# A change to a kernel

A Trainium2 kernel in raw Bass. Each change is traced through the code before it is run; then its result is given, and at the end why.

## The inputs

From the reference program:

~~~python
D_MODEL = 1024
BATCH = 1
SEQ = 256
DEPTH = 2
N_MIXERS = 2
N_POOL_LAYERS = (DEPTH + 1) // 2
N_GDN_LAYERS = DEPTH // 2
PLE_DIM = 256
D_FF = 4 * D_MODEL
POOL_WINDOWS = (2, 4, 8, 16)
N_POOL_GROUPS = len(POOL_WINDOWS)
POOL_GROUP = D_MODEL // N_POOL_GROUPS
GDN_HEADS = 8
GDN_HEAD_DIM = 128
GDN_KEY_DIM = GDN_HEADS * GDN_HEAD_DIM
GDN_VAL_DIM = GDN_HEADS * GDN_HEAD_DIM
GDN_CONV_DIM = 2 * GDN_KEY_DIM + GDN_VAL_DIM
GDN_IN_DIM = GDN_CONV_DIM + GDN_VAL_DIM + 2 * GDN_HEADS
CONV_WIDTH = 4
CHUNK = 64
DEEPNORM_ALPHA = (2.0 * DEPTH) ** 0.25
DEEPNORM_BETA = (8.0 * DEPTH) ** -0.25
LN_EPS = 1e-5
RMS_EPS = 1e-6
L2_EPS = 1e-6
DEPTH_2 = 1
HEAD_DIM = 64
N_NSA_HEADS = 8
N_NSA_KV = 2
NSA_GROUP = N_NSA_HEADS // N_NSA_KV
N_FOX_HEADS = 8
D_NSA = N_NSA_HEADS * HEAD_DIM
D_FOX = N_FOX_HEADS * HEAD_DIM
D_MIX = D_NSA + D_FOX
D_KV = N_NSA_KV * HEAD_DIM
D_PROJ = D_NSA + 6 * D_KV + 3 * N_NSA_HEADS + 3 * D_FOX + N_FOX_HEADS
CMP_BLOCK = 32
CMP_STRIDE = 16
TOP_K = 4
def setup_inputs(seed=0):
    out = dict(first_inputs(seed))
    for name, value in second_inputs(seed + 1).items():
        if name != "x":
            out[name + "_2"] = value
    return out
def setup_inputs(seed=0):
    import zlib
    import numpy as np
    out = dict(_drawn_inputs(seed))
    spreads = {}
    factors = {'gdn_norm_w': 4.139,
     'ple_gate_b': 6.258,
     'pe_cmp_k_2': 5.227,
     'b_router_2': 2.832,
     'b_up_2': 8.0,
     'b_down_2': 8.0,
     'ln_ple_2': 139.926,
     'ln_f_2': 22.457}
    for name, (base, spread) in spreads.items():
        noise = np.random.default_rng([zlib.crc32(name.encode()), seed]).standard_normal(out[name].shape)
        drawn = base * np.exp(spread * noise) if base else spread * noise
        out[name] = __import__('jax').numpy.asarray(drawn.astype(out[name].dtype))
    for name, factor in factors.items():
        out[name] = (out[name] * factor).astype(out[name].dtype)
    return out
~~~

## The kernel

This version passes the check below. Parts that the changes do not touch are left out, as marked.

~~~python
from contextlib import ExitStack
import numpy as np
import concourse.bass as bass
from concourse import mybir
F32 = mybir.dt.float32
F32R = mybir.dt.float32r
I32 = mybir.dt.int32
ALU = mybir.AluOpType
ACT = mybir.ActivationFunctionType
AX = mybir.AxisListType
P = 128
SEQ = 256
TILES = SEQ // P
D = 1024
KT = D // P
HEADS = 8
DFF = 4096
STEP = 512
# ... lines 19 to 32 left out
PASSES = 4
BIG = 1e30
# ... lines 35 to 46 stand in the diff
        "cmp_part_psum", "cmp_hid_psum", "fox_rows1_psum", "cmp_kv_psum", "fox_rows0_psum", "cmp_score_psum", "cmp_pT_psum", "cmp_o_psum", "router_psum",
        "router_rank_psum", "router_wT_psum", "router_ids_psum", "router_sorted_psum",
# ... lines 49 to 58 stand in the diff
        "cmp_part", "cmp_hv4", "att_kf", "cmp_kcc", "cmp_vblk", "fox_bias", "cmp_diff", "cmp_prob", "cmp_pT", "cmp_o",
        "router_top", "router_chosen", "router_rank", "router_weight", "router_perm", "router_wT", "router_ids",
        "router_sorted",
# ... lines 62 to 69 stand in the diff
def shape_tables():
    p = np.arange(P)[:, None]
    c = np.arange(P)[None, :]
    t = {}
    t["ident"] = (p == c)
# ... lines 75 to 94 left out
    bias = np.where(ok, -d, 0.0).reshape(P, 1, 2, 1, 16) * slopes.reshape(1, 2, 1, 4, 1)
    valid = np.broadcast_to(ok.reshape(P, 1, 2, 1, 16), bias.shape)
    t["cmp_bias"] = np.where(valid, bias, -BIG).reshape(P, -1)
# ... lines 98 to 131 left out
    at, where = 0, {}
# ... lines 133 to 160 left out
    for n, (c0, cn) in enumerate(ATT_COLS):
# ... lines 162 to 230 left out
def build(nc, places, tokens, weights, experts, rows, expert_b, b_down, ple_in, small, tables, bands, parts, heads_rows, out):
    with ExitStack() as ctx:
# ... lines 233 to 235 left out
        def sem(name):
            if name not in sems:
                sems[name] = ctx.enter_context(nc.semaphore(name))
            return sems[name]
# ... lines 240 to 258 left out
        ps = ctx.enter_context(nc.psum_tensor("ps", [P, 4, 1024], F32))
# ... lines 260 to 265 left out
        ident, ones, upto = table("ident"), table("ones"), table("upto")
# ... lines 267 to 275 left out
        def view(flat, shape):
            if len(shape) == 1:
                return flat
            names = "abcd"[:len(shape)]
            return flat.rearrange(f"p ({' '.join(names)}) -> p {' '.join(names)}", **{n: s for n, s in zip(names, shape)})
# ... lines 281 to 287 left out
        def fill(sp, name, slot, after=None, count=0, width=UNIT):
# ... lines 289 to 314 left out
        def flag_up(name):
            e = next(e for e in FLAGS if name in FLAGS[e])
            assert FLAGS[e][flags_up[e]] == name, (name, FLAGS[e][flags_up[e]])
            flags_up[e] += 1
            return sem(f"{e}_flags")
        def flag(name):
            e = next(e for e in FLAGS if name in FLAGS[e])
            return sem(f"{e}_flags"), FLAGS[e].index(name) + 1
        chained = {"v": 0, "a": 0}
        def link(eng, ins, which="v"):
            chained[which] += 1
            ins.then_inc(sem("chain_" + which), 1)
            eng.wait_ge(sem("chain_" + which), chained[which])
        V, A, G, T = nc.vector, nc.scalar, nc.gpsimd, nc.tensor
# ... lines 329 to 346 left out
            sp.dma_start(tab[:, later_at:eps_at], tables[:, later_at:eps_at]).then_inc(sem("small_loaded"), 16)
            sp.dma_start(par[:], small).then_inc(sem("small_loaded"), 16)
# ... lines 349 to 355 left out
        def v_layer_norm(v, tag, produce, gain, bias, meanwhile=None):
# ... lines 357 to 374 left out
            v.sem_inc(sem("row_used"), 1 if bias in EARLY else 2)
        def a_layer_norm(a, tag, t):
            a.wait_ge(sem(f"norm_var{t}"), count(LAYER_NORMS, tag))
            A.activation(std[:, t:t + 1], mv[:, t, 1:2], ACT.Sqrt, bias=eps(EPS5)).then_inc(sem(f"norm_std{t}"), 1)
# ... lines 379 to 387 left out
        def a_rms_norm(a, tag, t, ready=None, least=0):
# ... lines 389 to 391 left out
            A.activation(std[:, t:t + 1], mv[:, t, 1:2], ACT.Sqrt, bias=eps(EPS6), scale=1.0 / D).then_inc(sem(f"norm_std{t}"), 1)
        def pe_keep_running(bank_, columns):
            for n in range(columns // 256):
                T.matmul(bank_[:, 0:256], ident, tab[:, 0:256], start=True, stop=True, skip_group_check=True)
        def pe_transpose(pe, t, src, ready, least, pair=None, idle=None):
# ... lines 397 to 522 left out
        MLP_CHUNKS, MLP_BUFFERS, MLP_SPLIT_SLOT = 8 * MLP_STEPS, 4, 4
        GDN_UNITS, GDN_FIRST = 8, MLP_CHUNKS
# ... lines 525 to 534 left out
        def sp_mlp(sp, layer):
            ups = weights[places["unit"][f"mlp{layer}_up0"]:places["unit"][f"mlp{layer}_up0"] + 2 * MLP_STEPS]
            ups = ups.rearrange("(i j m) p n -> i j m p n", j=2, m=2)
            with sp.Fori(0, MLP_STEPS // 2 - 1) as i:
                for j in range(2):
                    sp.wait_ge(sem("part_low"), CHUNKS_BEFORE[layer] + 16 * i + 8 * j + 4)
                    sp.dma_start(ring[:, 2 * j, :], ups[i + 1, j, 0]).then_inc(unit_full[2 * j], 16)
                    sp.wait_ge(sem("part_low"), CHUNKS_BEFORE[layer] + 16 * i + 8 * j + 12)
# ... lines 543 to 552 left out
        def pe_mlp(pe, layer):
            mlp_base[layer] = taken[:4]
            base = CHUNKS_BEFORE[layer]
            def weights_of(g, buffer):
                pe.wait_ge(sem("part_low"), base + g + 1)
# ... lines 558 to 614 left out
        def v_part_low(v, chunk, raw, buffer):
            v.wait_ge(sem("part_high"), chunk + 1)
            high, low = split_buffer(MLP_SPLIT_SLOT, buffer)
            V.tensor_tensor(low, raw, high, ALU.subtract).then_inc(sem("part_low"), 1)
# ... lines 619 to 658 left out
        def a_part_high(a, chunk, raw, buffer):
            if not isinstance(chunk, int) or chunk >= MLP_BUFFERS:
                a.wait_ge(sem("part_used"), chunk - MLP_BUFFERS + 1)
            A.copy(split_buffer(MLP_SPLIT_SLOT, buffer)[0], raw).then_inc(sem("part_high"), 1)
# ... lines 663 to 701 left out
        qkvT = scratch(0, 24, SEQ)
# ... lines 703 to 705 left out
        beta, g_in, g_log, g_abs, g_dec, gc, exp_gc, bg, g_ea = (
# ... lines 707 to 710 left out
        slot01 = ring[:, 0:2, :].rearrange("p a b -> p (a b)")
        slot23 = ring[:, 2:4, :].rearrange("p a b -> p (a b)")
        def heads16(flat):
            return flat.rearrange("p (h t c) -> p h t c", h=HEADS, t=TILES)
        LT, TI, TT, PR = (slot01[:, 2048 * n:2048 * (n + 1)] for n in range(4))
        spread_beta, spread_gate, spread_k, spread_q = LT, TI, TT, PR
        DEC, QKT, VB = (slot23[:, 2048 * n:2048 * (n + 1)] for n in range(3))
        LT, KBG, KD = slot23[:, 6144:8192], LT[:, 0:1024], LT[:, 1024:2048]
# ... lines 719 to 727 left out
        NEAR = 4
        def tile_of(flat, t):
            return heads16(flat)[:, :, t, :]
# ... lines 731 to 734 left out
        def half(flat, g):
            return flat[:, 1024 * g:1024 * (g + 1)]
# ... lines 737 to 742 left out
        def gdn_chunk(n, c):
            return GDN_FIRST + 4 * (n - 1) + c
        def gdn_raw(n, c):
            return ring[:, n % 4, c * CHUNK:(c + 1) * CHUNK]
        def pe_gdn_in(pe):
            def parts(n, c):
                pe.wait_ge(sem("part_low"), gdn_chunk(n, c) + 1)
# ... lines 750 to 762 left out
            pe.wait_ge(sem("small_loaded"), 32)
# ... lines 764 to 768 left out
            m.then_inc(flag_up("gdn_ba_psum"), 1)
            pe.wait_ge(sem("gdn_x_low"), TILES)
            for n in range(1, 6):
                if n == 3:
# ... lines 773 to 778 left out
                    m.then_inc(flag_up("gdn_rows_psum"), 1)
# ... lines 780 to 822 left out
        def sp_gdn_rows_out(sp):
            sp.wait_ge(sem("gdn_rows"), 2)
            sp.dma_start(heads_rows[0:2].rearrange("n (h c) -> h n c", h=HEADS), rowsT.rearrange("p n t c -> p n (t c)"))\
              .then_inc(sem("gdn_rows_kept"), 16)
        def sp_gdn_spread(sp, n, to, done="gdn_spread"):
            sp.dma_start(to, heads_rows[n:n + 1, :].to_broadcast((P, HEADS * SEQ))).then_inc(sem(done), 16)
        def sp_gdn_rows_in(sp):
            sp.wait_ge(sem("gdn_rows_kept"), 16)
            sp.wait_ge(sem("part_low"), gdn_chunk(4, 3) + 1)
            sp_gdn_spread(sp, 0, spread_gate)
            sp_gdn_spread(sp, 1, spread_beta)
        def sp_gdn_norms(sp):
            for i, n in enumerate((1, 0)):
                sp.wait_ge(sem("gdn_rnorm"), i + 1)
                for row_ in range(2):
                    to = heads_rows[2 + n, 4 * SEQ * row_:4 * SEQ * (row_ + 1)].rearrange("(j c) -> j c", j=4)
                    sp.dma_start(to, root[row_:row_ + 97:32, n, :]).then_inc(sem("gdn_rows_kept"), 16)
            sp.wait_ge(sem("part_low"), gdn_chunk(5, 3) + 1)
            sp.wait_ge(sem("gdn_rows_kept"), 16 + 4 * 16)
# ... lines 842 to 844 left out
        def a_gdn_in(a):
# ... lines 846 to 855 left out
            a.wait_ge(sem("small_loaded"), 32)
# ... lines 857 to 862 left out
            A.activation(g_log, g_abs, ACT.Ln, bias=eps(ONE)).then_inc(flag_up("gdn_log"), 1)
            def taps(n):
                if n == 0:
                    a.wait_ge(sem("gdn_in_psum"), 1)
                else:
                    a.wait_ge(sem("part_used"), gdn_chunk(n + 1, 0))
                for b in range(4):
                    m = A.activation(qkvT[:, 4 * n + b, :], ps[:, n % 4, b * SEQ:(b + 1) * SEQ], ACT.Copy,
                                     scale=conv_w[:, 4 * n + b, 3:4])
                m.then_inc(sem("gdn_tap"), 1)
            def silu(n):
                a.wait_ge(sem("gdn_conv"), n + 1)
                A.activation(qkvT[:, 4 * n:4 * n + 4, :], qkvT[:, 4 * n:4 * n + 4, :], ACT.Silu).then_inc(sem("gdn_qkv"), 1)
            def roots():
                for i, n in enumerate((1, 0)):
                    a.wait_ge(sem("gdn_sum_psum"), i + 1)
                    A.activation(root[:, n, :], ps[:, 0, 512 * n:512 * n + SEQ], ACT.Sqrt, bias=eps(EPS6 if n else EPS6_128),
                                 scale=1.0 if n else float(P)).then_inc(sem("gdn_root"), 1)
            for n in range(6):
# ... lines 882 to 886 left out
                if n == 2:
                    a.wait_ge(sem("gdn_rows"), 1)
                    A.activation(exp_gc, gc, ACT.Exp).then_inc(flag_up("gdn_exp_gc"), 1)
# ... lines 890 to 896 left out
            for half_ in (1, 0):
                a.wait_ge(sem("gdn_diff"), 2 - half_)
                A.activation(half(DEC, half_), half(DEC, half_), ACT.Exp).then_inc(sem("gdn_exp"), 1)
            a.wait_ge(sem("part_used"), gdn_chunk(GDN_UNITS, 0))
            A.activation(z_silu, ps[:, 2:4, :], ACT.Silu).then_inc(flag_up("gdn_z"), 1)
        def v_gdn_in(v):
# ... lines 903 to 911 left out
            v.wait_ge(sem("small_loaded"), 32)
            link(v, V.tensor_scalar(neg_upto, upto, -1.0, BIG, ALU.add, ALU.mult))
            v.wait_ge(*flag("gdn_ba_psum"))
# ... lines 915 to 924 left out
            for n in range(6):
# ... lines 926 to 935 left out
                if n == 1:
                    v.wait_ge(*flag("gdn_rows_psum"))
# ... lines 938 to 945 left out
            V.tensor_tensor(bg, beta, exp_gc, ALU.mult).then_inc(flag_up("gdn_bg"), 1)
        def pe_gdn_inverse(pe):
            def far(t, name, lhs, rhs):
                for h in range(HEADS):
                    out_ = ps[:, 2 + t, h * P:(h + 1) * P]
                    if rhs is None:
                        m = T.transpose(out_, lhs[:, h, t * P:(t + 1) * P], ident)
                    else:
                        m = T.matmul(out_, lhs[:, h, t * P:(t + 1) * P], rhs[:, h, t * P:(t + 1) * P], start=True, stop=True)
                m.then_inc(flag_up(f"gdn_{name}{t}_psum"), 1)
# ... lines 956 to 969 left out
            def T_products(l):
                for t in range(TILES):
                    pe.wait_ge(*flag(f"gdn_TT{l - 1}_{t}"))
                    pe.wait_ge(*flag(f"gdn_P{l}_{t}"))
                    near_product(l, "T", t, near_TT, near_P)
            pe.wait_ge(sem("gdn_conv"), 6)
            pe.wait_ge(sem("gdn_root"), 2)
            pe.wait_ge(sem("gdn_unit"), 2)
            for t in range(TILES):
# ... lines 979 to 982 left out
                                     skip_group_check=True)
# ... lines 984 to 1010 stand in the diff
                    for j in (0, 2):
                        m = T.matmul(near_psum(0, t)[quarters[j + 1], 32 * h:32 * h + 32],
# ... lines 1013 to 1020 stand in the diff
                for h in range(HEADS):
                    at = slice(32 * h, 32 * h + 32)
                    T.matmul(near_psum(1, t)[quarters[1], at], near_TT[quarters[1], t, at], near_P[quarters[1], t, at],
                             start=True, stop=True, skip_group_check=True)
                    for j in (0, 2):
# ... lines 1026 to 1033 stand in the diff
                    at = slice(64 * h, 64 * h + 64)
                    m = T.matmul(ps[high, 0, 512 * t + 64 * h:512 * t + 64 * h + 64], system(LT, h, t)[low, high], mid_T[low, t, at],
                                 start=True, stop=True, skip_group_check=True)
                m.then_inc(flag_up(f"gdn_P6_{t}_psum"), 1)
            pe.wait_ge(*flag("gdn_diag_low"))
# ... lines 1039 to 1046 left out
        def a_gdn_inverse(a):
            def copy_P(l):
                for t in range(TILES):
                    a.wait_ge(*flag(f"gdn_P{l}_{t}_psum"))
                    A.copy(near_P[:, t, :], near_psum(0, t)).then_inc(flag_up(f"gdn_P{l}_{t}"), 1)
            def scaled_v(t):
                a.wait_ge(*flag(f"gdn_v{t}_psum"))
                for h in range(HEADS):
# ... lines 1055 to 1076 stand in the diff
                    m = A.copy(heads16(TT)[rows_, :, :, rows_].rearrange("p h t c -> p t h c"),
                               near_TT[rows_, :, :].rearrange("p t (h c) -> p t h c", h=HEADS))
                m.then_inc(flag_up(f"gdn_diag_{name}"), 1)
        def v_gdn_inverse(v):
            v.wait_ge(sem("gdn_spread"), 32)
            for half_ in (1, 0):
                for h in range(4 * half_, 4 * half_ + 4):
                    for t in range(TILES):
                        m = V.scalar_tensor_tensor(out=system(DEC, h, t), in0=system(spread_gate, h, t), scalar=gc[:, h, t:t + 1],
# ... lines 1086 to 1089 left out
            for half_ in (1, 0):
                blocks = qkvT[:, 8 + 4 * half_:12 + 4 * half_, :].rearrange("p a b -> p (a b)")
                V.tensor_tensor(blocks, blocks, half(spread_k, half_), ALU.mult).then_inc(sem("gdn_unit"), 1)
            v.wait_ge(sem("gdn_exp"), 2)
            by_tile = lambda flat, j: heads16(flat)[32 * j:32 * j + 32, :, :, 32 * j:32 * j + 32].rearrange("p h t c -> p t h c")
            for j in range(4):
                m = V.tensor_tensor(near[32 * j:32 * j + 32, :, :].rearrange("p t (h c) -> p t h c", h=HEADS), by_tile(DEC, j),
                                    by_tile(spread_beta, j), ALU.mult)
            m.then_inc(flag_up("gdn_near_decay"), 1)
            masks = [repeat(table(f"level{l}"), HEADS) for l in range(5)]
            ones32 = repeat(eye32, HEADS)
# ... lines 1101 to 1108 stand in the diff
                v.wait_ge(*flag(f"gdn_QK{t}_psum"))
                V.tensor_tensor(tile_of(QKT, t), tile_of(DEC, t), heads8(ps[:, 2 + t, :]), ALU.mult)                 .then_inc(flag_up(f"gdn_QKT{t}"), 1)
# ... lines 1111 to 1114 left out
            for t in range(TILES):
                v.wait_ge(*flag(f"gdn_near{t}"))
                masked(0, t)
# ... lines 1118 to 1120 left out
            for t in range(TILES):
# ... lines 1122 to 1127 stand in the diff
                    v.wait_ge(*flag(f"gdn_T{l}_{t}_psum"))
                    V.tensor_tensor(near_T[:, t, :], near_T[:, t, :], near_psum(1, t), ALU.subtract).then_inc(flag_up(f"gdn_T{l}_{t}"), 1)
# ... lines 1130 to 1145 stand in the diff
            for t in range(TILES):
                negated(tile_of(TT, t)[0:32, :, 32:64], slice(0, 32), t, 32)
                negated(tile_of(TT, t)[64:96, :, 96:128], slice(64, 96), t, 32).then_inc(flag_up(f"gdn_TT5_{t}"), 1)
# ... lines 1149 to 1151 left out
            for t in range(TILES):
                v.wait_ge(*flag(f"gdn_T6_{t}_psum"))
                negated(tile_of(TT, t)[0:64, :, 64:128], slice(0, 64), t, 64).then_inc(flag_up(f"gdn_TT6_{t}"), 1)
            whole_QK(1)
# ... lines 1156 to 1178 stand in the diff
            pe.wait_ge(*flag("gdn_diag_high"))
# ... lines 1180 to 1184 left out
            for h in range(HEADS):
                m = T.matmul(head(ps[:, 1, :], h), head(KBG, h), system(TT, h, 1), start=True, stop=True)
            m.then_inc(flag_up("gdn_wT_psum"), 1)
            pe.wait_ge(*flag("gdn_u0"))
# ... lines 1189 to 1196 left out
            pe.wait_ge(*flag("gdn_state"))
# ... lines 1198 to 1202 left out
            for h in range(HEADS):
                m = T.matmul(head(ps[:, 1, :], h), qkvT[:, h, P:SEQ], head(STATE, h), start=True, stop=True)
            m.then_inc(flag_up("gdn_os_psum"), 1)
            pe.wait_ge(*flag("gdn_vnew"))
# ... lines 1207 to 1209 left out
        def a_gdn_out(a):
            a_load_table(a, ACT.Sqrt)
            a.wait_ge(*flag("gdn_u0_psum"))
            A.copy(U0, ps[:, 0, :]).then_inc(flag_up("gdn_u0"), 1)
            a.wait_ge(*flag("gdn_state_psum"))
            A.copy(STATE, ps[:, 2, :]).then_inc(flag_up("gdn_state"), 1)
            def root(t):
                a.wait_ge(sem("gdn_o_sum"), t + 1)
                part = rms16[:, HEADS * t:HEADS * (t + 1)]
                A.activation(part, part, ACT.Sqrt, bias=eps(EPS6), scale=1.0 / P).then_inc(sem("gdn_o_root"), 1)
# ... lines 1220 to 1223 left out
            A.copy(VNEW, ps[:, 3, :]).then_inc(flag_up("gdn_vnew"), 1)
# ... lines 1225 to 1228 left out
        def v_gdn_out(v):
# ... lines 1230 to 1234 left out
            def square_sum(t):
                v.wait_ge(sem("gdn_o_square"), t + 1)
                V.tensor_reduce(rms16[:, HEADS * t:HEADS * (t + 1)], pre[:, t, :].rearrange("p (h c) -> p h c", c=P), AX.X, ALU.add)\
                 .then_inc(sem("gdn_o_sum"), 1)
            def normed(t):
                v.wait_ge(sem("gdn_o_root"), t + 1)
                part = rms16[:, HEADS * t:HEADS * (t + 1)]
                link(v, V.reciprocal(part, part))
                o = O[:, t, :].rearrange("p (h c) -> p h c", c=P)
                link(v, V.tensor_tensor(o, o, spread(part, P), ALU.mult))
                V.tensor_tensor(pre[:, t, :], O[:, t, :], z_silu[:, t, :], ALU.mult).then_inc(sem("gdn_y"), 1)
            square_sum(0)
            v.wait_ge(sem("gdn_zw"), 1)
# ... lines 1248 to 1254 left out
        def pool_router(pool):
            pool.wait_ge(sem("small_loaded"), 32)
            w = view(param("w_router"), (KT, EXPERTS))
# ... lines 1258 to 1263 stand in the diff
        def v_residual(v, done, pair, t):
# ... lines 1265 to 1267 left out
        SEL, WIN, FOX = range(3)
        HD = 64
        COLS = P + SEQ
        projT = scratch(0, 16, SEQ)
        qnT, kvcT, ksT, kwT, qfT, kfT = projT[:, 0:4], projT[:, 4:6], projT[:, 6], projT[:, 7], projT[:, 8:12], projT[:, 12:16]
        nat = scratch(4096, TILES, 288)
# ... lines 1274 to 1280 stand in the diff
        pc32 = view(slot01[:, 6656:7168], (16, 32))
        pcT = view(slot01[:, 7168:7680], (4, P))
        m_small = side[:, 1, 0:512]
        raw_c = view(m_small[:, 0:256], (16, 16))
        cmp_part = view(m_small[:, 0:256], (2, P))
# ... lines 1286 to 1292 stand in the diff
        f_cum = view(m_small[:, 472:488], (HEADS, TILES))
# ... lines 1294 to 1298 left out
        STEPS = [(b, r) for b in (SEL, WIN, FOX) for r in range(4)]
        def pe_att_in(pe):
# ... lines 1301 to 1304 left out
            def plain(out_, t, w, width, c0, cn):
                for k in range(KT):
                    m = T.matmul(out_, xT[:, k, t * P:(t + 1) * P], w[:, k * width + c0:k * width + c0 + cn],
# ... lines 1308 to 1357 left out
        def v_att_in(v):
            link(v, V.memset(cum_all, 0.0))
            V.memset(hv4, 0.0)
            V.memset(m_small[:, 272:352], 0.0).then_inc(flag_up("cmp_clear"), 1)
# ... lines 1362 to 1392 left out
        def a_att_in(a):
# ... lines 1394 to 1400 left out
            A.activation(f_log, f_abs, ACT.Ln, bias=eps(ONE)).then_inc(flag_up("fox_log"), 1)
# ... lines 1402 to 1484 left out
        def a_compress_exp(a):
            a.wait_ge(*flag("cmp_diff"))
            A.activation(raw_c, raw_c, ACT.Exp).then_inc(flag_up("cmp_exp"), 1)
        def v_compress(v):
# ... lines 1489 to 1497 left out
            bias, mask = view(table("cmp_bias"), (16, 16)), view(table("cmp_mask"), (16, 16))
# ... lines 1499 to 1519 left out
        def head_of(branch, r, half_):
            return 2 * r + half_ if branch == FOX else 4 * half_ + r
        def pe_attention(pe):
            def scores(n):
                branch, r = STEPS[n]
                if n == 0:
                    pe.wait_ge(*flag("fox_bias"))
                if n >= 2:
                    pe.wait_ge(sem("att_raw"), n - 1)
                for half_ in range(2):
                    rows_ = slice(HD * half_, HD * half_ + HD)
                    q = (qfT if branch == FOX else qnT)[rows_, r, :]
                    k = {SEL: ksT, WIN: kwT, FOX: kfT[:, r, :]}[branch][rows_, :]
                    out_ = ps[:, n % 2, 512 * half_:512 * half_ + COLS]
                    T.matmul(out_[:, 0:P], q[:, 0:P], k[:, 0:P], start=True, stop=True)
# ... lines 1535 to 1542 stand in the diff
                else:
                    pe.wait_ge(*flag("att_vf"))
# ... lines 1545 to 1551 stand in the diff
                pe.wait_ge(sem("att_probT"), n + 1)
                if r == 0:
                    if branch == SEL:
                        pe.wait_ge(*flag("cmp_o"))
                    else:
                        pe.wait_ge(sem("att_o"), branch)
                for half_ in range(2):
                    h = head_of(branch, r, half_)
                    def val(t):
                        return vf[:, t, HD * h:HD * h + HD] if branch == FOX else \
                            nat[:, t, 128 * branch + HD * half_:128 * branch + HD * half_ + HD]
                    o0, o1 = ps[:, 3, HD * h:HD * h + HD], ps[:, 3, 512 + HD * h:512 + HD * h + HD]
                    T.matmul(o0, probT[:, n % 2, 3 * half_, :], val(0), start=True, stop=True)
                    T.matmul(o1, probT[:, n % 2, 3 * half_ + 1, :], val(0), start=True, stop=False)
                    m = T.matmul(o1, probT[:, n % 2, 3 * half_ + 2, :], val(1), start=False, stop=True)
                m.then_inc(sem("att_value_psum"), 1)
            pe_compress_turn(pe)
            scores(0)
# ... lines 1570 to 1587 stand in the diff
                    else:
                        m = V.scalar_tensor_tensor(out=raw, in0=src, scalar=HD ** -0.5 * 2.0 ** (h + 1),
# ... lines 1590 to 1603 stand in the diff
            v.wait_ge(sem("att_prob"), 4 * b + 4)
            v.wait_ge(sem("att_o"), b + 1)
# ... lines 1606 to 1614 left out
            if b != SEL:
                v.sem_inc(sem("att_mix"), 1)
        def a_attention(a):
            def turn(n):
                a.wait_ge(sem("att_probT_psum"), n + 1)
                if n >= 2:
                    a.wait_ge(sem("att_value_psum"), n - 1)
                A.copy(probT[:, n % 2], view(ps[:, 2, 0:768], (6, P))).then_inc(sem("att_probT"), 1)
            def out_of(branch):
# ... lines 1624 to 1641 stand in the diff
            v.wait_ge(*flag("att_rms"))
            link(v, V.reciprocal(att4b, att4))
            g = row(v, "gn")
            for t in range(TILES):
                for q in range(2):
                    part = mix[:, t, 512 * q:512 * q + 512]
                    m = V.scalar_tensor_tensor(out=part, in0=part, scalar=att4b[:, 2 * t + q:2 * t + q + 1],
# ... lines 1649 to 1652 left out
        def a_att_mix(a):
# ... lines 1654 to 1659 left out
            A.activation(att4, att4, ACT.Sqrt, bias=eps(EPS6), scale=1.0 / 512).then_inc(flag_up("att_rms"), 1)
# ... lines 1661 to 1783 left out
        def a_router(a):
            a.wait_ge(*flag("router_top"))
            for t in range(TILES):
                A.activation(weight[:, t, :], logit[:, t, :], ACT.Exp, bias=neg_top[:, t:t + 1]).then_inc(sem("router_exp"), 1)
# ... lines 1788 to 1911 left out
        def pe_experts(pe, n):
            cnt, later = counter(n), later_counter(n)
            def chunk(k, r):
                q = r if isinstance(k, int) and k == 0 else FIRST + r
                turn = 0 if isinstance(k, int) and k == 0 else k - 1
                pe.wait_ge(unit_full[q % RING], 16 * (taken[q % RING] + EXPERTS * n + turn + q // RING + 1))
# ... lines 1918 to 1924 left out
            def bias(first_bank, pick, start=True):
# ... lines 1926 to 2018 left out
            def turn(g, u, which, blocks=4):
                pe.wait_ge(sem("moe_act"), cnt(5, g, u + 1))
                for c in range(blocks):
                    ins = T.transpose(bank(6)[:, c * P:(c + 1) * P], act[:, which, c * P:(c + 1) * P], ident)
                ins.then_inc(sem("moe_turned"), 1)
# ... lines 2024 to 2366 left out
        def v_experts(v, n):
# ... lines 2368 to 2409 left out
            def add(k, banks, pieces=range(4)):
                v.wait_ge(sem("moe_added"), sums_before(n, k))
                for i in pieces:
                    t, half_ = i // 2, i % 2
                    part = x[:, t, half_ * STEP:(half_ + 1) * STEP]
# ... lines 2415 to 2417 left out
            def add_bias(banks):
                for i in range(4):
                    t, half_ = i // 2, i % 2
                    part = x[:, t, half_ * STEP:(half_ + 1) * STEP]
# ... lines 2422 to 2452 left out
            def tail():
# ... lines 2454 to 2463 left out
                def gate_part(t, half_):
                    part = gate[t][:, half_ * STEP:(half_ + 1) * STEP]
                    v.wait_ge(sem("gate_part_psum"), 2 * t + half_ + 1)
                    v.wait_ge(sem("gate_added"), GATE_ADDED[(t, half_)] - 1)
                    if t == 0:
                        V.tensor_copy(part, bank(GATE_BANK)).then_inc(sem("gate_added"), 1)
                    else:
                        V.tensor_tensor(part, part, bank(GATE_BANK), ALU.add).then_inc(sem("gate_added"), 1)
                def gate_sum(i, expert, pieces=range(4)):
                    v.wait_ge(sem("gate_added"), GATE_ADDED[expert] - 4)
                    for n_ in pieces:
                        t, half_ = n_ // 2, n_ % 2
                        part = gate[t][:, half_ * STEP:(half_ + 1) * STEP]
                        by = weight_s[:, t, expert:expert + 1]
                        v.wait_ge(sem("gate_sum"), 4 * (i - 1) + n_ + 1)
                        if i == 1 and t == 1:
                            V.tensor_scalar(part, bank(banks[n_]), by, None, ALU.mult).then_inc(sem("gate_added"), 1)
# ... lines 2481 to 2483 left out
                def y_turned(i):
                    v.wait_ge(sem("gate_y_turned"), i)
                    blocks = bank(6).rearrange("p (c h r s) -> p h c r s", c=4, h=2, r=2)
# ... lines 2487 to 2643 left out
        def a_experts(a, n):
# ... lines 2645 to 2657 left out
            def sigmoid(g, u, which, width=STEP):
                a.wait_ge(sem("moe_gate"), cnt(5, g, u + 1))
                A.activation(act[:, which, 0:width], gate_c[:, 0:width], ACT.Sigmoid, scale=1.702).then_inc(sem("moe_sigmoid"), 1)
            def keep_turned(g, u, which, blocks=4):
                a.wait_ge(sem("moe_turned"), cnt(5, g, u + 1))
                A.copy(actT[:, which, 0:blocks], view(bank(6)[:, 0:blocks * P], (blocks, P))).then_inc(sem("moe_actT"), 1)
# ... lines 2664 to 2769 left out
        def a_gate_std(a, t, n):
# ... lines 2771 to 2773 left out
            A.activation(std[:, t:t + 1], mv[:, t, 1:2], ACT.Sqrt, bias=eps(EPS6), scale=1.0 / D).then_inc(sem("gate_std"), 1)
# ... lines 2775 to 2815 left out
        def v_final(v):
            v.wait_ge(sem("last_row_loaded"), 16)
            g = side[:, 0, :]
            for t in range(TILES):
                for half_ in range(2):
                    part = slice(512 * half_, 512 * half_ + 512)
                    v.wait_ge(sem("ple_gate"), 2 * TILES + 2 * t + half_ + 1)
                    V.tensor_tensor(ple2[:, t, part], ple2[:, t, part], gate[t][:, part], ALU.mult).then_inc(sem("ple_side"), 1)
                    v.wait_ge(sem("ple_side"), 2 * TILES + 2 * t + half_ + 1)
                    V.tensor_tensor(x[:, t, part], x[:, t, part], ple2[:, t, part], ALU.add).then_inc(sem("last_x"), 1)
            for t in range(TILES):
                v_rms_norm(v, "rnf", g, t)
        def a_final(a):
            a_load_table(a, ACT.Sigmoid)
            for t in range(TILES):
                a.wait_ge(sem("gate_rstd"), t + 1)
                for half_ in range(2):
                    part = slice(512 * half_, 512 * half_ + 512)
# ... lines 2834 to 2886 left out
        def _(pool):
            before_z = places["row"]["gate_b1"] + 1
# ... lines 2889 to 2896 stand in the diff
            pe_pool(pe)
# ... lines 2898 to 3031 left out
~~~

## The check

Each version is built for the chip and then run in the instruction-level simulator with its race detector on. The run must end, and the outputs must be finite and agree with the reference within bounds. A version can fail by a data race, a semaphore race, a deadlock, NaN or inf, wrong values, a read of memory that it has not written, or a refusal by the build. The simulator fills memory that was never written with NaN and refuses most reads of bytes that still belong to an earlier tile.

## Change 1, to the kernel above

~~~diff
--- before.py
+++ after.py
@@ -35,12 +35,12 @@
 LIMIT = 7.0
 FLAGS = {
     "tensor": (
-        "gdn_ba_psum", "gdn_rows_psum", "gdn_near0_psum", "gdn_near1_psum", "gdn_KK0_psum", "gdn_KK1_psum",
-        "gdn_P1_0_psum", "gdn_P1_1_psum", "gdn_v0_psum", "gdn_T1_0_psum", "gdn_T1_1_psum", "gdn_v1_psum",
-        "gdn_P2_0_psum", "gdn_P2_1_psum", "gdn_T2_0_psum", "gdn_T2_1_psum", "gdn_k0_psum",
-        "gdn_P3_0_psum", "gdn_P3_1_psum", "gdn_T3_0_psum", "gdn_T3_1_psum", "gdn_k1_psum",
-        "gdn_P4_0_psum", "gdn_P4_1_psum", "gdn_QK0_psum", "gdn_T4_0_psum", "gdn_T4_1_psum",
-        "gdn_P5_0_psum", "gdn_P5_1_psum", "gdn_QK1_psum", "gdn_T5_0_psum", "gdn_T5_1_psum",
+        "gdn_ba_psum", "gdn_rows_psum", "gdn_near0_psum", "gdn_near1_psum", "gdn_KK0_psum",
+        "gdn_P1_0_psum", "gdn_P1_1_psum", "gdn_v1_psum", "gdn_T1_0_psum", "gdn_T1_1_psum", "gdn_v0_psum",
+        "gdn_P2_0_psum", "gdn_P2_1_psum", "gdn_k1_psum", "gdn_T2_0_psum", "gdn_T2_1_psum", "gdn_k0_psum",
+        "gdn_P3_0_psum", "gdn_P3_1_psum", "gdn_KK1_psum", "gdn_T3_0_psum", "gdn_T3_1_psum", "gdn_QK0_psum",
+        "gdn_P4_0_psum", "gdn_P4_1_psum", "gdn_QK1_psum", "gdn_T4_0_psum", "gdn_T4_1_psum",
+        "gdn_P5_0_psum", "gdn_P5_1_psum", "gdn_T5_0_psum", "gdn_T5_1_psum",
         "gdn_P6_0_psum", "gdn_P6_1_psum", "gdn_T6_0_psum", "gdn_T6_1_psum",
         "gdn_u0_psum", "gdn_wT_psum", "gdn_state_psum", "gdn_o0_psum", "gdn_vnew_psum", "gdn_os_psum",
         "gdn_o1_psum", "att_kv_psum", "att_nat_psum", "att_qf_psum", "fox_cum_psum",
@@ -49,10 +49,10 @@
     ),
     "vector": (
         "gdn_ba", "gdn_g_in", "gdn_g", "gdn_bg", "gdn_near_decay", "gdn_near0", "gdn_near1", "gdn_M0_0", "gdn_M0_1",
-        "gdn_TT0_0", "gdn_TT0_1", "gdn_T0_0", "gdn_M1_0", "gdn_T0_1", "gdn_M1_1", "gdn_LT0",
-        "gdn_T1_0", "gdn_T1_1", "gdn_TT1_0", "gdn_TT1_1", "gdn_M2_0", "gdn_M2_1", "gdn_LT1",
-        "gdn_T2_0", "gdn_T2_1", "gdn_TT2_0", "gdn_TT2_1", "gdn_M3_0", "gdn_M3_1",
-        "gdn_T3_0", "gdn_T3_1", "gdn_TT3_0", "gdn_TT3_1", "gdn_M4_0", "gdn_M4_1",
+        "gdn_TT0_0", "gdn_TT0_1", "gdn_T0_0", "gdn_M1_0", "gdn_T0_1", "gdn_M1_1", "gdn_M2_0", "gdn_M2_1", "gdn_DB0", "gdn_LT0",
+        "gdn_T1_0", "gdn_T1_1", "gdn_TT1_0", "gdn_TT1_1", "gdn_DB1", "gdn_M3_0", "gdn_M3_1",
+        "gdn_T2_0", "gdn_T2_1", "gdn_TT2_0", "gdn_TT2_1", "gdn_q0", "gdn_q1", "gdn_M4_0", "gdn_M4_1",
+        "gdn_T3_0", "gdn_T3_1", "gdn_TT3_0", "gdn_TT3_1", "gdn_LT1",
         "gdn_T4_0", "gdn_T4_1", "gdn_TT4_0", "gdn_TT4_1", "gdn_QKT0",
         "gdn_T5_0", "gdn_T5_1", "gdn_TT5_0", "gdn_TT5_1", "gdn_P6_0", "gdn_P6_1", "gdn_TT6_0", "gdn_TT6_1", "gdn_QKT1",
         "gdn_wT", "cmp_clear", "att_kv", "att_nat", "cmp_in", "fox_f", "fox_lf",
@@ -62,8 +62,8 @@
     ),
     "scalar": (
         "gdn_beta", "gdn_log", "gdn_exp_gc", "gdn_z",
-        "gdn_P1_0", "gdn_P1_1", "gdn_VB0", "gdn_P2_0", "gdn_P2_1", "gdn_VB1", "gdn_P3_0", "gdn_P3_1", "gdn_KD",
-        "gdn_P4_0", "gdn_P4_1", "gdn_KBG", "gdn_P5_0", "gdn_P5_1", "gdn_diag_low", "gdn_diag_high", "gdn_u0", "gdn_state", "gdn_vnew",
+        "gdn_P1_0", "gdn_P1_1", "gdn_VB1", "gdn_P2_0", "gdn_P2_1", "gdn_VB0", "gdn_KBG", "gdn_P3_0", "gdn_P3_1", "gdn_KD",
+        "gdn_P4_0", "gdn_P4_1", "gdn_P5_0", "gdn_P5_1", "gdn_diag_low", "gdn_diag_high", "gdn_u0", "gdn_state", "gdn_vnew",
         "att_qn", "att_gates", "fox_log", "att_qf", "cmp_exp", "att_vf", "att_rms",
     ),
 }
@@ -984,27 +984,30 @@
                 m.then_inc(flag_up(f"gdn_near{t}_psum"), 1)
             pe.wait_ge(*flag("gdn_z"))
             far(0, "KK", k, k)
-            far(1, "KK", k, k)
             P_products(1)
             pe.wait_ge(sem("gdn_qkv"), 6)
+            far(1, "v", v, None)
+            T_products(1)
             pe.wait_ge(*flag("gdn_LT0"))
             far(0, "v", v, None)
-            T_products(1)
-            pe.wait_ge(*flag("gdn_LT1"))
-            far(1, "v", v, None)
             P_products(2)
+            pe.wait_ge(*flag("gdn_VB1"))
+            far(1, "k", k, None)
             T_products(2)
             pe.wait_ge(*flag("gdn_VB0"))
             far(0, "k", k, None)
             P_products(3)
+            pe.wait_ge(*flag("gdn_KBG"))
+            far(1, "KK", k, k)
             T_products(3)
-            pe.wait_ge(*flag("gdn_VB1"))
-            far(1, "k", k, None)
+            pe.wait_ge(*flag("gdn_KD"))
+            pe.wait_ge(*flag("gdn_q1"))
+            far(0, "QK", k, q)
             P_products(4)
-            pe.wait_ge(sem("gdn_unit"), 3)
-            pe.wait_ge(*flag("gdn_KD"))
-            far(0, "QK", k, q)
+            pe.wait_ge(*flag("gdn_LT1"))
+            far(1, "QK", k, q)
             T_products(4)
+            pe_keep_running(ps[:, 0, 256:512], 512)
             for t in range(TILES):
                 pe.wait_ge(*flag(f"gdn_T4_{t}"))
                 for h in range(HEADS):
@@ -1013,8 +1016,7 @@
                                      system(LT, h, t)[quarters[j], 32 * j + 32:32 * j + 64],
                                      near_T[quarters[j], t, 32 * h:32 * h + 32], start=True, stop=True, skip_group_check=True)
                 m.then_inc(flag_up(f"gdn_P5_{t}_psum"), 1)
-            pe.wait_ge(*flag("gdn_KBG"))
-            far(1, "QK", k, q)
+            pe_keep_running(ps[:, 1, 256:512], 256)
             for t in range(TILES):
                 pe.wait_ge(*flag(f"gdn_TT4_{t}"))
                 pe.wait_ge(*flag(f"gdn_P5_{t}"))
@@ -1026,8 +1028,9 @@
                         m = T.matmul(near_psum(1, t)[quarters[j], at], near_P[quarters[j + 1], t, at],
                                      near_TT[quarters[j + 1], t, at], start=True, stop=True, skip_group_check=True)
                 m.then_inc(flag_up(f"gdn_T5_{t}_psum"), 1)
+            pe_keep_running(ps[:, 0, 256:512], 512)
             low, high = slice(0, 64), slice(64, 128)
-            pe.wait_ge(sem("gdn_pool"), 5)
+            pe.wait_ge(sem("gdn_pool"), 4)
             for t in range(TILES):
                 pe.wait_ge(*flag(f"gdn_T5_{t}"))
                 for h in range(HEADS):
@@ -1055,22 +1058,23 @@
                     m = A.activation(system(VB, h, t), ps[:, 2 + t, h * P:(h + 1) * P], ACT.Copy, scale=beta[:, h, t:t + 1])
                 m.then_inc(flag_up(f"gdn_VB{t}"), 1)
             copy_P(1)
+            scaled_v(1)
+            copy_P(2)
             scaled_v(0)
-            copy_P(2)
-            scaled_v(1)
+            a.wait_ge(*flag("gdn_k1_psum"))
+            a.wait_ge(*flag("gdn_DB1"))
+            for h in range(HEADS):
+                m = A.activation(KBG[:, h * P:(h + 1) * P], ps[:, 3, h * P:(h + 1) * P], ACT.Copy, scale=bg[:, h, 1:2])
+            m.then_inc(flag_up("gdn_KBG"), 1)
             copy_P(3)
             a.wait_ge(*flag("gdn_k0_psum"))
             for h in range(HEADS):
                 m = A.activation(KD[:, h * P:(h + 1) * P], ps[:, 2, h * P:(h + 1) * P], ACT.Copy, scale=system(DEC, h, 0)[:, P - 1:P])
             m.then_inc(flag_up("gdn_KD"), 1)
             copy_P(4)
-            a.wait_ge(*flag("gdn_k1_psum"))
-            for h in range(HEADS):
-                m = A.activation(KBG[:, h * P:(h + 1) * P], ps[:, 3, h * P:(h + 1) * P], ACT.Copy, scale=bg[:, h, 1:2])
-            m.then_inc(flag_up("gdn_KBG"), 1)
             copy_P(5)
             a.wait_ge(*flag("gdn_TT4_1"))
-            a.wait_ge(sem("gdn_pool"), 3)
+            a.wait_ge(sem("gdn_pool"), 2)
             for name, blocks in (("low", (2, 3)), ("high", (0, 1))):
                 for j in blocks:
                     rows_ = slice(32 * j, 32 * j + 32)
@@ -1101,8 +1105,13 @@
             def masked(l, t):
                 out_ = near_P[:, t, :] if l == 0 else near_M[:, l - 1, t, :]
                 V.tensor_tensor(heads8(out_), heads8(near[:, t, :]), masks[l], ALU.mult).then_inc(flag_up(f"gdn_M{l}_{t}"), 1)
+            def decay_beta(t):
+                V.tensor_tensor(tile_of(LT, t), tile_of(DEC, t), tile_of(spread_beta, t), ALU.mult).then_inc(flag_up(f"gdn_DB{t}"), 1)
+            def unit_q(half_):
+                blocks = qkvT[:, 4 * half_:4 * half_ + 4, :].rearrange("p a b -> p (a b)")
+                V.tensor_tensor(blocks, blocks, half(spread_q, half_), ALU.mult).then_inc(flag_up(f"gdn_q{half_}"), 1)
             def whole_L(t):
-                v.wait_ge(sem("gdn_pool"), 2)
+                v.wait_ge(*flag(f"gdn_DB{t}"))
                 v.wait_ge(*flag(f"gdn_KK{t}_psum"))
                 V.tensor_tensor(tile_of(LT, t), tile_of(LT, t), heads8(ps[:, 2 + t, :]), ALU.mult).then_inc(flag_up(f"gdn_LT{t}"), 1)
             def whole_QK(t):
@@ -1122,6 +1131,9 @@
                 v.wait_ge(*flag(f"gdn_TT0_{t}"))
                 V.transpose(near_T[:, t, :], near_TT[:, t, :]).then_inc(flag_up(f"gdn_T0_{t}"), 1)
                 masked(1, t)
+            masked(2, 0)
+            masked(2, 1)
+            decay_beta(0)
             whole_L(0)
             for l in range(1, NEAR + 1):
                 for t in range(TILES):
@@ -1130,16 +1142,22 @@
                 for t in range(TILES):
                     v.wait_ge(*flag(f"gdn_T{l}_{t}"))
                     V.transpose(near_TT[:, t, :], near_T[:, t, :]).then_inc(flag_up(f"gdn_TT{l}_{t}"), 1)
-                if l < NEAR:
-                    masked(l + 1, 0)
-                    masked(l + 1, 1)
                 if l == 1:
+                    decay_beta(1)
+                if l == 2:
+                    v.wait_ge(sem("gdn_rows_kept"), 16 + 5 * 16)
+                    unit_q(0)
+                    unit_q(1)
+                if l < NEAR - 1:
+                    masked(l + 2, 0)
+                    masked(l + 2, 1)
+                if l == 3:
                     whole_L(1)
             whole_QK(0)
             def negated(to, rows_, t, cols):
                 return V.tensor_scalar(to, ps[rows_, 1, 512 * t:512 * t + HEADS * cols].rearrange("p (h c) -> p h c", h=HEADS),
                                        -1.0, None, ALU.mult)
-            v.wait_ge(sem("gdn_pool"), 3)
+            v.wait_ge(sem("gdn_pool"), 2)
             for t in range(TILES):
                 v.wait_ge(*flag(f"gdn_T5_{t}_psum"))
                 negated(heads8(mid_T[32:64, t, :])[:, :, 0:32], slice(32, 64), t, 32).then_inc(flag_up(f"gdn_T5_{t}"), 1)
@@ -1156,23 +1174,15 @@
         def pool_gdn_inverse(pool):
             pool.wait_ge(sem("gdn_root"), 2)
             G.memset(mid_T[0:32, :, :], 0.0).then_inc(sem("gdn_pool"), 1)
-            pool.wait_ge(sem("gdn_spread"), 32)
-            pool.wait_ge(sem("gdn_exp"), 2)
-            pool.wait_ge(sem("part_low"), gdn_chunk(GDN_UNITS - 1, 3) + 1)
-            G.tensor_tensor(LT, DEC, spread_beta, ALU.mult).then_inc(sem("gdn_pool"), 1)
-            pool.wait_ge(sem("gdn_unit"), 2)
+            pool.wait_ge(*flag("gdn_M2_1"))
             G.memset(TT, 0.0).then_inc(sem("gdn_pool"), 1)
-            pool.wait_ge(sem("gdn_rows_kept"), 16 + 5 * 16)
-            q = qkvT[:, 0:8, :].rearrange("p a b -> p (a b)")
-            G.tensor_tensor(q, q, spread_q, ALU.mult).then_inc(sem("gdn_unit"), 1)
         def pool_gdn_middle(pool):
             pool.wait_ge(*flag("gdn_T4_1"))
-            pool.wait_ge(sem("gdn_zw"), 1)
             for j in range(2):
                 rows_ = slice(32 * j, 32 * j + 32)
                 to = mid_T[rows_, :, :].rearrange("p t (h c) -> p t h c", h=HEADS)[:, :, :, rows_]
                 from_ = near_T[rows_, :, :].rearrange("p t (h c) -> p t h c", h=HEADS)
-                pool.wait_ge(sem("gdn_pool"), 3 + j)
+                pool.wait_ge(sem("gdn_pool"), 2 + j)
                 G.tensor_copy(to, from_).then_inc(sem("gdn_pool"), 1)
         def pe_gdn_out(pe):
             head = lambda flat, h: flat[:, h * P:(h + 1) * P]
@@ -1258,6 +1268,7 @@
             G.tensor_tensor(w, w, spread(param("ln2"), EXPERTS), ALU.mult).then_inc(sem("router_scaled"), 1)
         def pool_gdn_z(pool):
             pool.wait_ge(*flag("gdn_z"))
+            pool.wait_ge(sem("gdn_pool"), 4)
             pool.wait_ge(sem("small_loaded"), 32)
             z16 = z_silu.rearrange("p t (h c) -> p (t h) c", c=P)
             G.tensor_tensor(z16, z16, repeat(param("norm_w"), 16), ALU.mult).then_inc(sem("gdn_zw"), 1)
@@ -1274,7 +1285,8 @@
         vf = scratch(4672, TILES, 512)
         cmp_in = scratch(5696, 32, 32)
         fox_bias = scratch(6656, HEADS, COLS)
-        prob = view(slot01[:, 0:1536], (2, 2, COLS))
+        PROBS = 3
+        prob = view(slot23[:, 0:768 * PROBS], (PROBS, 2, COLS))
         probT = view(slot01[:, 1536:3072], (2, 6, P))
         o_att = view(slot01[:, 3072:6144], (3, TILES, 512))
         v_blk = view(slot01[:, 6144:6656], (2, 4, HD))
@@ -1286,7 +1298,7 @@
         c16 = m_small[:, 256:272]
         hid = view(m_small[:, 272:336], (2, 2, 16))
         kcc = m_small[:, 336:352]
-        mx = view(m_small[:, 352:368], (2, 8))
+        mx = view(m_small[:, 488:512], (PROBS, 8))
         f_c, f_abs, f_log = (view(m_small[:, 368 + 16 * n:384 + 16 * n], (HEADS, TILES)) for n in range(3))
         sums = view(m_small[:, 416:464], (3, TILES, HEADS))
         att4, att4b = m_small[:, 464:468], m_small[:, 468:472]
@@ -1535,8 +1547,6 @@
                     m = T.matmul(out_[:, P:COLS], q[:, P:SEQ], k, start=True, stop=True)
                 m.then_inc(sem("att_score_psum"), 1)
             def turn(n):
-                pe.wait_ge(sem("att_raw"), n + 1)
-                pe_keep_running(ps[:, n % 2, 0:512], 512)
                 pe.wait_ge(sem("att_prob"), n + 1)
                 if n >= 1:
                     pe.wait_ge(sem("att_probT"), n)
@@ -1545,7 +1555,7 @@
                 for half_ in range(2):
                     for b in range(3):
                         at = (3 * half_ + b) * P
-                        m = T.transpose(ps[:, 2, at:at + P], prob[:, n % 2, half_, b * P:(b + 1) * P], ident)
+                        m = T.transpose(ps[:, 2, at:at + P], prob[:, n % PROBS, half_, b * P:(b + 1) * P], ident)
                 m.then_inc(sem("att_probT_psum"), 1)
             def values(n):
                 branch, r = STEPS[n]
@@ -1570,18 +1580,20 @@
             scores(1)
             pe_compress_out(pe)
             for n in range(len(STEPS)):
-                turn(n)
                 if n + 2 < len(STEPS):
                     scores(n + 2)
-                values(n)
+                turn(n)
+                if n >= 1:
+                    values(n - 1)
+            values(len(STEPS) - 1)
         def v_attention(v):
             for n, (branch, r) in enumerate(STEPS):
                 v.wait_ge(sem("att_score_psum"), n + 1)
-                if n >= 2:
-                    v.wait_ge(sem("att_probT_psum"), n - 1)
+                if n >= PROBS:
+                    v.wait_ge(sem("att_probT_psum"), n - PROBS + 1)
                 for half_ in range(2):
                     h = head_of(branch, r, half_)
-                    raw, src = prob[:, n % 2, half_, :], ps[:, n % 2, 512 * half_:512 * half_ + COLS]
+                    raw, src = prob[:, n % PROBS, half_, :], ps[:, n % 2, 512 * half_:512 * half_ + COLS]
                     if branch == FOX:
                         m = V.scalar_tensor_tensor(out=raw, in0=src, scalar=HD ** -0.5, in1=fox_bias[:, h, :],
                                                    op0=ALU.mult, op1=ALU.subtract)
@@ -1590,14 +1602,14 @@
                                                    in1=table("neg_dist"), op0=ALU.mult, op1=ALU.add)
                 m.then_inc(sem("att_raw"), 1)
                 v.wait_ge(sem("att_raw"), n + 1)
-                top = view(mx[:, n % 2, 0:4], (2, TILES))
-                V.tensor_reduce(top[:, :, 0:1], prob[:, n % 2, :, 0:P], AX.X, ALU.max, negate=True)
-                link(v, V.tensor_reduce(top[:, :, 1:2], prob[:, n % 2, :, P:COLS], AX.X, ALU.max, negate=True))
+                top = view(mx[:, n % PROBS, 0:4], (2, TILES))
+                V.tensor_reduce(top[:, :, 0:1], prob[:, n % PROBS, :, 0:P], AX.X, ALU.max, negate=True)
+                link(v, V.tensor_reduce(top[:, :, 1:2], prob[:, n % PROBS, :, P:COLS], AX.X, ALU.max, negate=True))
                 scale = ones[:, 0:4] if branch == FOX else table("slopes")[:, 4 * r:4 * r + 4]
-                V.tensor_tensor(mx[:, n % 2, 4:8], mx[:, n % 2, 0:4], scale, ALU.mult).then_inc(sem("att_top"), 1)
+                V.tensor_tensor(mx[:, n % PROBS, 4:8], mx[:, n % PROBS, 0:4], scale, ALU.mult).then_inc(sem("att_top"), 1)
                 if n == 0:
                     v_compress_out(v)
-                if r == 2 and branch > SEL:
+                if r == 3 and branch > SEL:
                     v_att_branch(v, branch - 1)
             v_att_branch(v, FOX)
         def v_att_branch(v, b):
@@ -1624,18 +1636,20 @@
                 a.wait_ge(sem("att_value_psum"), 4 * branch + 4)
                 A.copy(o_att[:, branch], view(ps[:, 3, :], (TILES, 512))).then_inc(sem("att_o"), 1)
             for n, (branch, r) in enumerate(STEPS):
-                if r == 1 and branch > SEL:
-                    out_of(branch - 1)
                 a.wait_ge(sem("att_top"), n + 1)
                 for half_ in range(2):
                     h = head_of(branch, r, half_)
                     for t, (c0, c1) in enumerate(((0, P), (P, COLS))):
-                        m = A.activation(prob[:, n % 2, half_, c0:c1], prob[:, n % 2, half_, c0:c1], ACT.Exp,
-                                         bias=mx[:, n % 2, 4 + 2 * half_ + t:5 + 2 * half_ + t],
+                        part = prob[:, n % PROBS, half_, c0:c1]
+                        m = A.activation(part, part, ACT.Exp, bias=mx[:, n % PROBS, 4 + 2 * half_ + t:5 + 2 * half_ + t],
                                          scale=1.0 if branch == FOX else 2.0 ** -(h + 1),
                                          accum_out=sums[:, branch, t, h:h + 1])
                 m.then_inc(sem("att_prob"), 1)
-                turn(n)
+                if r == 1 and branch > SEL:
+                    out_of(branch - 1)
+                if n >= 1:
+                    turn(n - 1)
+            turn(len(STEPS) - 1)
             a_load_table(a, ACT.Sqrt)
             out_of(FOX)
         def v_att_mix(v):
@@ -2889,8 +2903,8 @@
             pool_rows(pool, 0, before_z)
             pool_router(pool)
             pool_gdn_inverse(pool)
+            pool_gdn_middle(pool)
             pool_gdn_z(pool)
-            pool_gdn_middle(pool)
             pool_rows(pool, before_z, places["row"]["ln_f"])
         @block.tensor
         def _(pe):
~~~

### Trace

1. The hunks in order.
- FLAGS: tensor, vector and scalar orders change; `gdn_DB0/1` and `gdn_q0/1` are new.
- `pe_gdn_inverse`: the `far` calls on `ps[:, 2]` and `ps[:, 3]` are reordered with new waits; three `pe_keep_running` calls write `ps[:, 0, 256:512]` and `ps[:, 1, 256:512]`; `gdn_pool` 5 becomes 4.
- `a_gdn_inverse`: `scaled_v` order swaps; the KBG block moves up with a wait on `gdn_DB1`; `gdn_pool` 3 becomes 2.
- `v_gdn_inverse`: `decay_beta` and `unit_q` take over two Pool products; the masks are issued earlier.
- Pool: the LT and q products go with their waits; `G.memset(TT, 0.0)` waits on `gdn_M2_1`; `pool_gdn_middle` runs before `pool_gdn_z`, which waits for `gdn_pool` 4.
- Attention: `prob` gets 3 buffers in `slot23[:, 0:2304]`; `mx` moves to `m_small[:, 488:512]`; `scores`, `turn`, `values`, `out_of` and `v_att_branch` are reordered.

2. Flag order. Tensor issues KK0, P1, v1, T1, v0, P2, k1, T2, k0, P3, KK1, T3, QK0, P4, QK1, T4, P5, T5. Scalar issues P1, VB1, P2, VB0, KBG, P3, KD, P4, P5. Vector issues M2, DB0, LT0; then T1, TT1, DB1, M3; T2, TT2, q0, q1, M4; T3, TT3, LT1; T4, TT4, QKT0. All three match the tuples, so the assert in `flag_up` holds.

3. Bank pair `ps[:, 2]`. Writers are KK0, v0, k0, QK0. v0 waits `gdn_LT0`, the reader of KK0. k0 waits `gdn_VB0`. QK0 waits `gdn_KD` and `gdn_q1`, a vector count that includes q0. Each writer follows the last reader.

4. Bank pair `ps[:, 3]`. Writers are v1, k1, KK1, QK1. v1 follows `pe.wait_ge(*flag("gdn_z"))`. k1 waits `gdn_VB1`, KK1 waits `gdn_KBG`, QK1 waits `gdn_LT1`. Is there a cycle? KBG needs `gdn_DB1`, which follows TT1 and needs only `gdn_T1_1_psum`, raised before k1. LT1 needs `gdn_KK1_psum` and `gdn_T3_1_psum`, both raised before PE waits on LT1. No cycle forms.

5. KBG and KD overwrite `spread_beta`, since both are halves of `slot01[:, 0:2048]`. The last reader is `decay_beta(1)`, and `a.wait_ge(*flag("gdn_DB1"))` stands before both writes on ScalarE. `bg` is covered too, since `gdn_bg` is earlier in the vector count.

6. `decay_beta` writes LT in `slot23[:, 6144:8192]`, the upper half of ring slot 3. The removed Pool code waited for `part_low` at `gdn_chunk(GDN_UNITS - 1, 3) + 1`; unit 7 lies in slot 7 % 4 = 3. VectorE itself reads that raw chunk in `v_part_low`, after waiting on `part_high`. `decay_beta(0)` follows waits on PE-fed flags behind `gdn_z`, and that flag follows `part_used` at `gdn_chunk(GDN_UNITS, 0)`. Those chunks were consumed after their `part_low`, so the write is ordered. `gdn_spread` 32 and `gdn_exp` 2 are already waited on at the top of `v_gdn_inverse`.

7. `G.memset(TT, 0.0)` overwrites `spread_k`. The old wait was `gdn_unit` 2. PE waits `gdn_unit` 2 before `gdn_near{t}_psum`. VectorE waits `gdn_near{t}` before `masked(0, t)`, and `gdn_M2_1` comes later in the count. The lines linking `gdn_near{t}` to the PSUM flag are left out; the printed `gdn_unit` products precede M2_1 in VectorE's queue anyway.

8. `gdn_pool` counts: mid_T memset 1, TT memset 2, copies 3 and 4. The waits 2 + j give 2 and 3; PE and `pool_gdn_z` wait for 4. Every value is reached. `unit_q` keeps the `16 + 5 * 16` wait. The silu of q is ordered through `gdn_qkv` 6, which PE waits for before T1, and VectorE waits on `gdn_T1_t_psum`.

9. The added `pe_keep_running` calls. The P6 line writes `ps[high, 0, 512 * t + 64 * h : ...]`, and `negated` reads `ps[rows_, 1, 512 * t : 512 * t + HEADS * cols]`. So tile 0 lives in the first bank of each pair, 512 fp32 by the Trainium skill, page "PSUM — Partial Sum Buffer". The same page says two engines on one bank and quadrant collide even at disjoint columns. The definition of `near_psum` is left out; `negated` shows that `near_psum(1, t)` begins at column 512 t of `ps[:, 1]`.
- First call, bank 0: does anyone still read it? The reader is `copy_P(4)`. `T_products(4)` waited on `gdn_P4_0` and `gdn_P4_1` just before. Free.
- Second call, bank 2: the reader is the T4 subtraction of tile 0. The P5 loop waited on `gdn_T4_0` and `gdn_T4_1`. Bank 0 is being read by `copy_P(5)` but is not the target. Free.
- Third call, bank 0: the T5 loop waited on `gdn_P5_0` and `gdn_P5_1`. VectorE reads `ps[:, 1]` at that time, another pair. P6 later rewrites columns 256:512 with `start=True`, and matmuls complete in program order. Each call lands on a drained bank.

10. Attention loop on PE. The order is scores 0, 1; then s2, t0; s3, t1, v0; through t11, v10, v11. `scores(n + 2)` waits `att_raw` n + 1, the reader of `ps[:, n % 2]`. `turn(n)` waits `att_prob` n + 1 and `att_probT` n, so `ps[:, 2]` is drained. ScalarE runs exp n, then turn n - 1, which needs `att_value_psum` n - 2, that is values(n - 3), issued by PE in trip n - 2.

11. Branch edge, n = 5. ScalarE runs exp5, `out_of(0)`, `turn(4)`. `out_of(0)` needs `att_value_psum` 4, values(3), in PE trip 4 after turn(4). That needs `att_prob` 5 and `att_probT` 4, both raised in ScalarE's trip 4. values(4) then waits `att_probT` 5 and `att_o` 1, raised in ScalarE's trip 5. s7 opens PE trip 5 and needs `att_raw` 6, which VectorE gives once `att_probT_psum` reaches 3. At n = 7 `v_att_branch(v, 0)` needs `att_prob` 4 and `att_o` 1, both long raised. n = 9 and 11 repeat this, and the tail ends with counts of 12.

12. Buffers. `prob[:, n % 3]` is rewritten at n ≥ 3 after `att_probT_psum` n - 2, the transpose of step n - 3, which followed `att_prob` n - 2. That also frees `mx[:, n % 3]`. `mx` at 488:512 starts where `f_cum` ends and holds 3 × 8 words; columns 0:4 are written by the reduces and 4:8 by the product before any read.

13. Compress interplay. At n = 0 `v_compress_out` is unmoved. turn(0) now comes after s2, which needs `att_raw` 1, raised before it. values(0) still waits on `cmp_o`.

14. `prob` now occupies ring slot 2, columns 0:2304. Do attention weights or a prefetch occupy it? The first write follows `att_score_psum` 1, a matmul issued after `pe_att_in`. The sync-queue `fill` lines for that phase are left out, so no printed line shows a DMA into slot 2 in that window.

15. Weighing. The flag orders, semaphore counts and both reordered pipelines close on printed waits. The riskiest new printed accesses are the dummy matmuls into banks 0 and 2, closed by `pe.wait_ge(*flag(f"gdn_P{l}_{t}"))`, the `gdn_T4_{t}` wait and the `gdn_P5_{t}` wait. The ring-slot move of step 14 remains the open risk. The forecast is a pass.

Verdict before the run: it passes the check (chance of passing: 72 in 100).

### Result

The version passed the check. It also gave the right result on a Trainium2 chip.

## Why change 1 passed

A near version failed with a data race:

~~~text
RaceCondition: Serialization hazard (Pool instruction with Q7 core 0 reading SBUF partitions 32-47 then Pool instruction with Q7 core 2 reading SBUF partitions 32-47): the earlier instruction is Pool instruction #18 and engine Pool is only synchronized with Pool instructions through #17 when the current instruction issues; two Q7 cores both reading, or both writing, the same 16 SBUF partitions at the same time can corrupt data and hang the Pool engine (seen on trn2 hardware). Make the Pool engine wait for the earlier instruction's completion before it issues the current one.
Earlier instruction:
[cut]
~~~

From that version to this one:

~~~diff
--- before.py
+++ after.py
@@ -1269,4 +1269,5 @@
         def pool_gdn_z(pool):
             pool.wait_ge(*flag("gdn_z"))
+            pool.wait_ge(sem("gdn_pool"), 4)
             pool.wait_ge(sem("small_loaded"), 32)
             z16 = z_silu.rearrange("p t (h c) -> p (t h) c", c=P)
~~~

The weakest place was the Pool queue, where the change puts `pool_gdn_z` directly after `pool_gdn_middle`. The last copy there (j = 1) reads `near_T` on partitions 32 to 63; the next product reads `z16`, likely on all partitions. They share no named buffer, so only `pool.wait_ge(sem("gdn_pool"), 4)` separates them: two memsets and two copies give 4.

The near version lacks that line. Its message names core 0 and then core 2 reading partitions 32-47, with Pool synchronized through #17 but not #18. The pair is cut; #18 is likely the j = 1 copy and #17 the j = 0 copy, covered by the wait for 3.

The deciding rule comes from the message: two Q7 cores must not both read, or both write, the same 16 partitions at once. The Trainium skill, "GPSIMD Engine Reference", agrees that consecutive Pool instructions are no barrier.

In the earlier kernel the product came first, and `pool.wait_ge(sem("gdn_zw"), 1)` protected the copies. This version was also right on a chip; a chip run of the near version is not shown.

The trace in hindsight. Steps 2 to 4, 9 and 10 to 12 carried the forecast and recount correctly, except that step 11's "both long raised" is not enforced for `att_o` 1: nothing VectorE has waited for by n = 7 follows `out_of(0)`. That wait is still safe, because `out_of(0)` needs only `att_top` 6 from VectorE, and `att_value_psum` 4 is raised before s7. The deciding line was touched only as a count: step 8 confirms 4 is reached but never asks what the Pool wait prevents, and the removed `gdn_zw` wait is not listed. Step 15 called the dummy matmuls the riskiest new accesses and so passed over the reordered Pool pair.

Step 6 is false in "`decay_beta(0)` follows waits on PE-fed flags behind `gdn_z`": the first such flag is `gdn_KK0_psum`, awaited in `whole_L(0)`, after `decay_beta(0)`. That write rests on VectorE's wait on `gdn_exp` 2, which ScalarE raises after waiting on `gdn_diff`, a VectorE increment behind VectorE's own `v_part_low`, whose placement is left out.

Steps 9 (`near_psum`) and 14 rested on left-out lines; step 7 named some, but closed on the printed `gdn_unit` products. The pass settles step 14's doubt: no race on ring slot 2 was reported.

To carry over. When a change reorders Pool instructions, check each new pair of neighbours for a wait on the earlier one's completion, even if they share no buffer, above all where one starts at a partition other than 0. A removed Pool wait on a Pool-raised semaphore, like `gdn_zw` here, needs a counterpart in the new order if two Pool instructions there still have two Q7 cores both reading, or both writing, the same 16 partitions.
